# A change to a kernel

A Trainium2 kernel in raw Bass. Each change is traced through the code before it is run; then its result is given, and at the end why.

## The inputs

From the reference program:

~~~python
D_MODEL = 1024
BATCH = 1
SEQ = 256
DEPTH = 2
N_META = 16
CHUNK = 128
RET_HEADS = 8
RET_DK = D_MODEL // (2 * RET_HEADS)
RET_DV = 2 * RET_DK
SB_HEADS = 8
SB_DH = D_MODEL // (2 * SB_HEADS)
D_FF = ((8 * D_MODEL // 3 + 255) // 256) * 256
ROPE_BASE = 10000.0
EPS = 1e-6
COL_SIZES = [RET_HEADS * RET_DK, RET_HEADS * RET_DK, RET_HEADS * RET_DV, RET_HEADS * RET_DV,
             SB_HEADS * SB_DH, SB_HEADS * SB_DH, SB_HEADS * SB_DH, D_MODEL, D_MODEL]
D_IN = int(sum(COL_SIZES))
SPLITS = [int(s) for s in np.cumsum(COL_SIZES)[:-1]]
kernel_name = "hybrid_retention_stickbreaking_macaron"
_drawn_inputs = setup_inputs
def setup_inputs(seed: int = 0) -> dict:
    key = jax.random.key(seed)
    ks = jax.random.split(key, 20)
    f32 = jnp.float32
    def w(k, shape, fan_in):
        return jax.random.normal(k, shape, f32) * fan_in ** -0.5
    def gain(k, shape):
        return 1.0 + 0.01 * jax.random.normal(k, shape, f32)
    return {
        "x": jax.random.normal(ks[0], (BATCH, SEQ, D_MODEL), f32),
        "meta": jax.random.normal(ks[1], (N_META, D_MODEL), f32),
        "ffn1_norm": gain(ks[2], (DEPTH, D_MODEL)),
        "ffn1_w_gu": w(ks[3], (DEPTH, D_MODEL, 2 * D_FF), D_MODEL),
        "ffn1_w_down": w(ks[4], (DEPTH, D_FF, D_MODEL), D_FF),
        "mix_norm": gain(ks[5], (DEPTH, D_MODEL)),
        "w_in": w(ks[6], (DEPTH, D_MODEL, D_IN), D_MODEL),
        "ret_gn": gain(ks[7], (DEPTH, RET_HEADS * RET_DV)),
        "w_ret_proj": w(ks[8], (DEPTH, RET_HEADS * RET_DV, D_MODEL), RET_HEADS * RET_DV),
        "w_sb_proj": w(ks[9], (DEPTH, SB_HEADS * SB_DH, D_MODEL), SB_HEADS * SB_DH),
        "w_out": w(ks[10], (DEPTH, D_MODEL, D_MODEL), D_MODEL),
        "ffn2_norm": gain(ks[11], (DEPTH, D_MODEL)),
        "ffn2_w_gu": w(ks[12], (DEPTH, D_MODEL, 2 * D_FF), D_MODEL),
        "ffn2_w_down": w(ks[13], (DEPTH, D_FF, D_MODEL), D_FF),
        "final_norm": gain(ks[14], (D_MODEL,)),
    }
def setup_inputs(seed=0):
    import zlib
    import numpy as np
    out = dict(_drawn_inputs(seed))
    spreads = {}
    factors = {'ffn1_norm': 7.91, 'mix_norm': 5.114, 'ret_gn': 8.0, 'ffn2_norm': 8.0, 'final_norm': 5.756}
    for name, (base, spread) in spreads.items():
        noise = np.random.default_rng([zlib.crc32(name.encode()), seed]).standard_normal(out[name].shape)
        drawn = base * np.exp(spread * noise) if base else spread * noise
        out[name] = __import__('jax').numpy.asarray(drawn.astype(out[name].dtype))
    for name, factor in factors.items():
        out[name] = (out[name] * factor).astype(out[name].dtype)
    return out
~~~

## The kernel

This version passes the check below. Parts that the changes do not touch are left out, as marked.

~~~python
from contextlib import ExitStack
import concourse.bass as bass
import numpy as np
from concourse import mybir
F32 = mybir.dt.float32
F32R = mybir.dt.float32r
ALU = mybir.AluOpType
ACT = mybir.ActivationFunctionType
P = 128
D = 1024
DEPTH = 2
N_META = 16
SEQ = 256
T = N_META + SEQ
HEADS = 8
DK = 64
DV = 128
D_FF = 2816
EPS = 1e-6
DC = D // P
FC = D_FF // P
ITERS = FC // 2
BLOCKS = 8
# ... lines 24 to 39 stand in the diff
S_Y = 2 * U_Y
S_OUT = S_Y + len(Y_STEPS)
MIX = S_OUT + 8
OUT_BANKS = [6, 4, 0, 2]
OUT_AFTER = [None, 5, 6, 7]
PER_LAYER = 2 * FFN + MIX
UNITS = U_Y - U_V + len(Y_UNITS)
# ... lines 47 to 56 stand in the diff
            return ctx.enter_context(nc.sbuf_tensor(name, shape, dt))
        def sem(name):
            return ctx.enter_context(nc.semaphore(name))
        raw = sb("raw", [P, RING, PIECE])
        w_hi = sb("w_hi", [P, RING, PIECE], F32R)
        w_lo = sb("w_lo", [P, RING, PIECE], F32R)
        h = sb("h", [P, DC, T])
        xh = sb("xh", [P, DC, T], F32R)
        xl = sb("xl", [P, DC, T], F32R)
        gh = sb("gh", [P, FC, T], F32R)
# ... lines 67 to 80 stand in the diff
        gain = sb("gain", [P, 3 * DEPTH + 1, DC])
        gn_gain = sb("gn_gain", [P, DEPTH, HEADS])
        eps = sb("eps", [P, 1])
        scl = sb("scl", [P, 2, T])
        act = sb("act", [P, 2, T])
# ... lines 86 to 88 left out
        ssq = sb("ssq", [P, 2, T])
        ms = sb("ms", [P, T])
        r = sb("r", [P, T])
        dec = sb("dec", [P, SCORES])
        ro = sb("ro", [P, T])
        rs, rr = gv[:, 0, :], gv[:, 1, :]
        rs_hi, rs_lo = gh[:, MERGE_C, :], gl[:, MERGE_C, :]
        r_cos, r_sin = scl[:, 0, :], scl[:, 1, :]
        rn = xg[:, 1, 0, :]
        sa = ssq[:, :, :].rearrange("p a t -> p (a t)")[:, 0:SCORES]
# ... lines 99 to 108 stand in the diff
        def twice(ap, q0):
            return ap[:, q0:T].unsqueeze(1).to_broadcast([P, 2, T - q0])
        def pair(n, q0):
            return bank[:, n:n + 2, q0:T]
        def first_query(l):
            return N_META if isinstance(l, int) and l == DEPTH - 1 else 0
        def pair_of(keys, c):
# ... lines 116 to 121 stand in the diff
            return l * UNITS + (u - U_V + 1)
        def layers(eng, layer):
            with eng.Fori(0, DEPTH - 1) as l:
                layer(l)
            layer(DEPTH - 1)
        raw_ready = [sem(f"raw_ready{i}") for i in range(RING)]
        hi_ready, lo_ready, piece_done = sem("hi_ready"), sem("lo_ready"), sem("piece_done")
        gains_in, gn_gains_in, table_in, squares_in = sem("gains_in"), sem("gn_gains_in"), sem("table_in"), sem("squares_in")
        h_loaded = [sem(f"h_loaded{p}") for p in range(PAIRS)]
        pads_ready, masks_ready, out_stored = sem("pads_ready"), sem("masks_ready"), sem("out_stored")
        scaled_out, out_ready, last_out = sem("scaled_out"), sem("out_ready"), sem("last_out")
        h_new, x_scaled, xh_ready, x_ready = sem("h_new"), sem("x_scaled"), sem("xh_ready"), sem("x_ready")
        sq_ready, ssq_added, ssum_done = sem("sq_ready"), sem("ssq_added"), sem("ssum_done")
        ms_ready, rms_ready, r_ready = sem("ms_ready"), sem("rms_ready"), sem("r_ready")
        gate_scaled, gate_act, up_gated = sem("gate_scaled"), sem("gate_act"), sem("up_gated")
        g_val, gh_ready, g_ready = sem("g_val"), sem("gh_ready"), sem("g_ready")
        unit_evicted, swapped, rot_cos, rot_sin, rotated = sem("unit_evicted"), sem("swapped"), sem("rot_cos"), sem("rot_sin"), sem("rotated")
        r_rotary, v_summed = sem("r_rotary"), sem("v_summed")
        v_turned, v_ready, rg_ready, sig_ready = sem("v_turned"), sem("v_ready"), sem("rg_ready"), sem("sig_ready")
        ret_scores, ret_decayed, ret_o, ro_ready = sem("ret_scores"), sem("ret_decayed"), sem("ret_o"), sem("ro_ready")
        rs_ready, rs_split, ret_var = sem("rs_ready"), sem("rs_split"), sem("ret_var")
        ln_ready, rr_ready, rn_ready, gated, rh_ready, ret_ready = (sem("ln_ready"), sem("rr_ready"), sem("rn_ready"),
                                                                  sem("gated"), sem("rh_ready"), sem("ret_ready"))
# ... lines 145 to 150 stand in the diff
        def _(sp_):
            def load(j, n):
                sp_.dma_start(raw[:, j, :], stream[n]).then_inc(raw_ready[j], 16)
            def load_h(p):
                sp_.dma_start(h[:, 2 * p:2 * p + 2, :], h_in[:, 2 * p:2 * p + 2, :]).then_inc(h_loaded[p], 16)
            load(0, 0)
            load_h(1)
            load(1, 1)
            load_h(3)
# ... lines 160 to 166 stand in the diff
            sp_.dma_start(table[:, :], tables).then_inc(table_in, 16)
            sp_.dma_start(gn_gain[:, :, :], gn_gains).then_inc(gn_gains_in, 16)
            with sp_.Fori(2, DEPTH * PER_LAYER // RING) as i:
                for j in range(RING):
                    sp_.wait_ge(lo_ready, i * RING + (j - RING + 1))
                    load(j, i * RING + j)
            for p in (0, 1, 3, 2):
                if p < PAIRS - 1:
                    sp_.wait_ge(out_ready, p + 1)
                else:
                    sp_.wait_ge(last_out, 1)
                sp_.dma_start(h_out[:, 2 * p:2 * p + 2, :], h[:, 2 * p:2 * p + 2, N_META:T]).then_inc(out_stored, 16)
            sp_.wait_ge(out_stored, 16 * PAIRS)
        @block.gpsimd
# ... lines 181 to 198 stand in the diff
            pool.wait_ge(scaled_out, DC)
            pool.tensor_tensor(h[:, DC - 2:DC, N_META:T], h[:, DC - 2:DC, N_META:T], twice(r, N_META),
                               ALU.mult).then_inc(last_out, 1)
        @block.scalar
        def _(eng):
# ... lines 204 to 254 left out
            def mixer(l):
                base = l * PER_LAYER + FFN
                qf = first_query(l)
                for s in range(MIX):
# ... lines 259 to 266 left out
                    if s % 2 and u < U_V:
# ... lines 268 to 270 left out
                        for q in range(4):
                            a, b = 32 * q, 32 * (q ^ 1)
                            eng.activation(act[b:b + 32, :, q0:T], bank[a:a + 32, 2 * (u % 2):2 * (u % 2) + 2, q0:T],
                                           ACT.Copy).then_inc(swapped, 1)
                    k = s // 2 - 1 - U_SV
                    if s % 2 == 0 and 0 <= k < 2:
                        eng.wait_ge(v_turned, l * 6 + (4 + k + 1))
                        eng.activation(sv[:, 0:2, 256 * k:256 * k + 256],
                                       bank[:, 6, :].rearrange("p (i f) -> p i f", i=2), ACT.Copy).then_inc(v_ready, 1)
                        eng.activation(sv[0:TOK[2][1], 2, 256 * k:256 * k + 256],
                                       bank[0:TOK[2][1], 7, 0:256], ACT.Copy).then_inc(v_ready, 1)
                    if s % 2 and U_G <= u < U_SK:
# ... lines 283 to 297 stand in the diff
                    hd = (s - RET0 - 2) // 2
                    if (s - RET0) % 2 == 0 and 0 <= hd < HEADS:
                        eng.wait_ge(ret_var, l * HEADS + (hd + 1))
                        eng.activation(rr[:, qf:T], bank[:, 5, qf:T], ACT.Ln, bias=eps[:, 0:1]).then_inc(ln_ready, 1)
                        eng.wait_ge(ln_ready, l * HEADS + (hd + 1))
                        eng.activation(rr[:, qf:T], rr[:, qf:T], ACT.Exp, scale=-0.5).then_inc(rr_ready, 1)
                    hd = (s - SB0) // 2
                    if (s - SB0) % 2 == 0 and 0 <= hd < HEADS:
                        eng.wait_ge(z_done, l * HEADS + (hd + 1))
                        eng.activation(sa[:, qf:], bank[:, 6, qf:SCORES], ACT.Abs).then_inc(sa_step, 1)
                        eng.wait_ge(sa_step, l * 3 * HEADS + (3 * hd + 1))
                        eng.activation(sa[:, qf:], sa[:, qf:], ACT.Exp, scale=-1.0).then_inc(sa_step, 1)
                        eng.wait_ge(sa_step, l * 3 * HEADS + (3 * hd + 2))
# ... lines 311 to 317 stand in the diff
                    hd = (s - SB0 - 1) // 2
                    if (s - SB0) % 2 == 1 and 0 <= hd < HEADS:
                        eng.wait_ge(cum_done, l * HEADS + (hd + 1))
                        eng.activation(pa[:, qf:], bank[:, 6, qf:SCORES], ACT.Exp).then_inc(pa_ready, 1)
                    k = s - (SB0 + 2 * HEADS)
                    if 0 <= k < PAIRS:
                        for gate, unit in ((ga, U_GA[k]), (gb, U_GB + k)):
                            eng.wait_ge(unit_evicted, evicted(l, unit))
# ... lines 326 to 334 left out
            def layer(l):
                ffn(l, 0)
                mixer(l)
                ffn(l, 1)
# ... lines 339 to 352 left out
        def _(eng):
# ... lines 354 to 421 left out
            def mixer(l):
# ... lines 423 to 426 left out
                for s in range(MIX):
# ... lines 428 to 449 left out
                    if (s - RET0) % 2 == 1 and 0 <= hd < HEADS:
# ... lines 451 to 455 left out
                        eng.wait_ge(rg_ready, l * PAIRS + (hd // 2 + 1))
                        eng.scalar_tensor_tensor(rn[:, qf:T], rn[:, qf:T], gn_gain[:, bass.ds(l, 1), hd], rg[:, hd, qf:T],
                                                 ALU.mult, ALU.mult).then_inc(gated, 1)
                    hd = (s - RET0 - 4) // 2
                    if (s - RET0) % 2 == 0 and 0 <= hd < HEADS:
                        eng.wait_ge(rh_ready, l * HEADS + (hd + 1))
                        eng.tensor_tensor(gl[:, RET_C + hd, qf:T], rn[:, qf:T], gh[:, RET_C + hd, qf:T].bitcast(F32),
                                          ALU.subtract).then_inc(ret_ready, 1)
                    hd = (s - RET0 - 2) // 2
# ... lines 465 to 473 stand in the diff
                        eng.wait_ge(sp_made, l * 2 * HEADS + 2 * (hd + 1))
                        eng.tensor_tensor(sp_lo[:, qf:], sp[:, qf:], sp_hi[:, qf:].bitcast(F32), ALU.subtract).then_inc(sp_ready, 1)
                    hd = (s - SB0 - 4) // 2
                    if (s - SB0) % 2 == 0 and 0 <= hd < HEADS:
                        eng.wait_ge(sbh_ready, l * HEADS + (hd + 1))
                        c, f0 = SB_C + hd // 2, DK * (hd % 2)
                        eng.tensor_tensor(gl[f0:f0 + DK, c, qf:T], bank[f0:f0 + DK, 7, qf:T],
                                          gh[f0:f0 + DK, c, qf:T].bitcast(F32), ALU.subtract).then_inc(sb_ready, 1)
# ... lines 482 to 496 left out
                    if s % 2 and u < U_Y:
                        q0 = first_kept(u, qf)
                        res, rb = pair(2 * (u % 2), q0), twice(r, q0)
# ... lines 500 to 504 left out
                        elif u < U_SK or U_SV <= u < U_SV + 2:
                            if u == U_V:
                                eng.wait_ge(rot_sin, l * U_V + U_V)
                            if U_V < u <= U_G:
                                eng.wait_ge(v_turned, l * 6 + (u - U_V))
                            if U_G < u < U_SK:
                                eng.wait_ge(rg_ready, l * PAIRS + (u - U_G))
                            if u == U_SV:
                                eng.wait_ge(rg_ready, l * PAIRS + PAIRS)
                            if u == U_SV + 1:
# ... lines 515 to 525 stand in the diff
                        else:
                            dst, k = (ga, U_GA.index(u)) if u < U_GB else (gb, u - U_GB)
                            c = 2 * k
                            eng.tensor_tensor(dst[:, c:c + 2, q0:T], res, rb, ALU.mult).then_inc(unit_evicted, 1)
                    if S_Y <= s < S_OUT and Y_STEPS[s - S_Y][1] == "s":
                        j, _, k, _ = Y_STEPS[s - S_Y]
                        c = 2 * k
                        eng.wait_ge(sig_ready, l * 2 * PAIRS + (2 * k + 2))
                        eng.tensor_tensor(gb[:, c:c + 2, qf:T], pair(Y_BANKS[j % 3], qf), gb[:, c:c + 2, qf:T],
                                          ALU.mult).then_inc(unit_evicted, 1)
                        eng.wait_ge(unit_evicted, evicted(l, U_Y + j))
                        eng.tensor_tensor(ga[:, c:c + 2, qf:T], ga[:, c:c + 2, qf:T], gb[:, c:c + 2, qf:T],
                                          ALU.add).then_inc(y_merged, 1)
                        if s == S_OUT - 1:
                            merged_lo(k)
# ... lines 541 to 546 stand in the diff
                    if s % 2 == 0 and 0 <= k < 4:
                        n = TOK[2][1]
                        turned = bank[:, 4, :].rearrange("p (i m f) -> p i m f", i=2, m=2)
                        turned2 = bank[0:n, 5, 0:2 * P].rearrange("p (m f) -> p m f", m=2)
                        eng.wait_ge(v_turned, l * 6 + (k + 1))
                        if k:
                            eng.wait_ge(v_ready, l * 12 + 2 * k)
                        eng.tensor_reduce(vsum[:, 0:2, :], turned, mybir.AxisListType.X, ALU.add).then_inc(v_summed, 1)
                        eng.tensor_reduce(vsum[0:n, 2, :], turned2, mybir.AxisListType.X, ALU.add).then_inc(v_summed, 1)
                        eng.wait_ge(v_summed, l * 8 + 2 * (k + 1))
                        eng.scalar_tensor_tensor(rv[:, 0:2, 256 * k:256 * k + 256].rearrange("p i (m f) -> p i m f", m=2),
                                                 vsum[:, 0:2, :].unsqueeze(3).to_broadcast([P, 2, 2, P]), -1.0 / DV, turned,
                                                 ALU.mult, ALU.add).then_inc(v_ready, 1)
                        eng.scalar_tensor_tensor(rv[0:n, 2, 256 * k:256 * k + 256].rearrange("p (m f) -> p m f", m=2),
                                                 vsum[0:n, 2, :].unsqueeze(2).to_broadcast([n, 2, P]), -1.0 / DV, turned2,
# ... lines 562 to 573 stand in the diff
                ffn(l, 1)
            eng.memset(gv[:, :, :], 0.0).then_inc(g_ready, 1)
            eng.wait_ge(gains_in, 16)
            for p in range(PAIRS):
                eng.wait_ge(h_loaded[p], 16)
                scale_h(0, p, 0)
                if p == 0:
                    split_lo(0, 0)
                lo_of_h(0, p, 0)
                if p == 1:
                    split_lo(1, 1)
            split_lo(2, 2)
# ... lines 586 to 592 stand in the diff
            eng.wait_ge(scaled_out, DC)
            for p in range(PAIRS - 1):
                eng.tensor_tensor(h[:, 2 * p:2 * p + 2, N_META:T], h[:, 2 * p:2 * p + 2, N_META:T], twice(r, N_META),
                                  ALU.mult).then_inc(out_ready, 1)
        @block.tensor
        def _(pe):
            def use(n, slot, blocks, before=None):
                pe.wait_ge(lo_ready, n + 1)
                for b, (hi, lo, out, first, last) in enumerate(blocks):
# ... lines 602 to 607 left out
                    mm = pe.matmul(out, wl, hi, start=False, stop=last)
# ... lines 609 to 612 left out
            def sum_of_squares(rnd, q0, final=False):
# ... lines 614 to 616 left out
                mm = pe.matmul(bank[:, 4, q0:T], ones, ssq[:, 1, q0:T], start=False, stop=not final)
                if final:
                    pe.wait_ge(sq_ready, rnd * PAIRS + PAIRS)
                    pe.matmul(bank[:, 4, q0:T], ones, sqh[:, 0, q0:T], start=False, stop=False)
                    mm = pe.matmul(bank[:, 4, q0:T], ones, sqh[:, 1, q0:T], start=False, stop=True)
# ... lines 622 to 662 left out
            def turn_values(b):
                for m in range(2):
                    for j, (t0, n) in enumerate(TOK):
                        out = bank[0:n, b, 256 * j + P * m:256 * j + P * m + P] if j < 2 else bank[0:n, b + 1, P * m:P * m + P]
                        mm = pe.transpose(out, scl[:, m, t0:t0 + n], ident)
                mm.then_inc(v_turned, 1)
            def mixer(l):
                base = l * PER_LAYER + FFN
                rnd = l * 3 + 1
                qf = first_query(l)
                def piece(s, blocks, before=None):
# ... lines 674 to 688 stand in the diff
                    before = {}
                    if s == 2:
                        before[0] = lambda: sum_of_squares(rnd, 0)
                    hd = (s - SB0 - 2) // 2
                    if (s - SB0) % 2 == 0 and 0 <= hd < HEADS:
                        before[3] = lambda hd=hd: subtract_sums(hd)
                    if s < S_Y:
                        if s % 2 == 0 and 2 <= u < U_V + 2:
                            pe.wait_ge(rot_cos, l * U_V + (u - 1))
# ... lines 698 to 723 left out
                    for u0, cnt, first, b in ((U_V, 4, 0, 4), (U_SV, 2, 4, 6)):
                        k = s // 2 - 1 - u0
                        if s % 2 == 0 and 0 <= k < cnt:
                            if s == 2 * U_V + 2:
                                pe.wait_ge(squares_in, 32)
                            pe.wait_ge(unit_evicted, evicted(l, u0 + k))
# ... lines 730 to 745 stand in the diff
                        pe.wait_ge(rs_split, l * HEADS + (hd + 1))
                        pe.matmul(bank[:, 5, qf:T], ones_r, rs_hi[:, qf:T], start=True, stop=False)
                        pe.matmul(bank[:, 5, qf:T], ones_r, rs_lo[:, qf:T], start=False, stop=True).then_inc(ret_var, 1)
# ... lines 749 to 759 stand in the diff
                                           qz[:, hd // 2, hd % 2, q:T], start=(i == 0), stop=True, skip_group_check=True)
                        mm.then_inc(ret_scores, 1)
                    hd = (s - SB0 - 3) // 2
                    if (s - SB0) % 2 == 1 and 0 <= hd < HEADS:
# ... lines 764 to 791 stand in the diff
                ffn(l, 1)
            layers(pe, layer)
            sum_of_squares(3 * DEPTH, N_META, True)
def piece_stream(a):
    pieces = []
    def k_halves(w, c0, cols, halves=2):
        for half in range(halves):
            part = w[half * 4 * P:(half + 1) * 4 * P, c0:c0 + cols]
            pieces.append(part.reshape(4, P, cols).transpose(1, 0, 2).reshape(P, PIECE))
    def ffn(gu, down):
# ... lines 802 to 804 left out
        for q in range(QUADS):
            for c in range(ITERS - 2):
                part = down[c * 2 * P:(c + 1) * 2 * P, q * 4 * P:(q + 1) * 4 * P]
                pieces.append(part.reshape(2, P, 4, P).transpose(1, 2, 0, 3).reshape(P, PIECE))
            for half in range(2):
                part = down[(FC - 4) * P:, (q * 4 + half * 2) * P:(q * 4 + half * 2 + 2) * P]
# ... lines 811 to 824 left out
def constants():
    f = np.float32
    row = np.arange(P)
    freq = f(10000.0) ** (-np.arange(0, DK, 2, dtype=f) / f(DK))
    angle = (np.arange(T, dtype=f)[None, :] * freq[row % 32][:, None]).astype(f)
    sign = np.where(row % DK < DK // 2, -1.0, 1.0)[:, None]
# ... lines 831 to 842 stand in the diff
    from concourse.bass_utils import run_bass_kernel_spmd
    a = {k: np.asarray(v) for k, v in inputs.items()}
    tokens = np.concatenate([a["meta"], a["x"][0]], axis=0)
    norms = [n for l in range(DEPTH) for n in (a["ffn1_norm"][l], a["mix_norm"][l], a["ffn2_norm"][l])]
# ... lines 847 to 861 left out
~~~

## The check

Each version is built for the chip and then run in the instruction-level simulator with its race detector on. The run must end, and the outputs must be finite and agree with the reference within bounds. A version can fail by a data race, a semaphore race, a deadlock, NaN or inf, wrong values, a read of memory that it has not written, or a refusal by the build. The simulator fills memory that was never written with NaN and refuses most reads of bytes that still belong to an earlier tile.

## Change 1, to the kernel above

~~~diff
--- before.py
+++ after.py
@@ -24,16 +24,17 @@
 PIECE = BLOCKS * P
 RING = 4
 TOK = [(0, P), (P, P), (2 * P, T - 2 * P)]
-SEG = [0, T, T + (T - P)]
-SCORES = T + (T - P) + (T - 2 * P)
-KEYS = 4 * T + 3 * P - T
+TAIL, TAIL0 = T - 2 * P, 2 * P
+TILES = TOK[:2]
+SEG = [0, T]
+SCORES = T + (T - P)
 GU = 4 * ITERS
 QUADS = 2
 FFN = GU + QUADS * ITERS
 U_Q, U_K, U_V, U_G, U_SK, U_SV, U_GB, U_Y = 0, 2, 4, 8, 12, 14, 22, 26
-U_SQ = [16, 19]
-U_GA = [17, 18, 20, 21]
-W_IN_UNITS = [*range(12), 14, 15, 16, 17, 12, 18, 19, 13, *range(20, 26)]
+U_SQ = [16, 17]
+U_GA = [18, 19, 20, 21]
+W_IN_UNITS = [*range(12), 14, 15, 16, 17, 12, 13, *range(18, 26)]
 Y_UNITS = [("r", 0), ("r", 1), ("r", 2), ("s", 0), ("s", 1), ("s", 2), ("r", 3), ("s", 3)]
 Y_STEPS = [(j, kind, pr, half) for j, (kind, pr) in enumerate(Y_UNITS) for half in range(2 if kind == "r" else 1)]
 Y_BANKS = [0, 2, 4]
@@ -47,10 +48,12 @@
 PAIRS = DC // 2
 ADDS = PAIRS - 1
 RET0, SB0 = 24, 37
+RET_TAIL, SB_TAIL = 20, 36
 NEG = -2.0 ** 100
 C_COS, C_SIN, C_DECAY = 0, T, 2 * T
-C_ONES, C_IDENT, C_NEG, C_CUM, C_ALL = (P * i for i in range(5))
-SQUARES = 5 * P
+C_TAIL = C_DECAY + HEADS * T
+C_ONES, C_IDENT, C_NEG, C_CUM, C_ALL, C_NEG_TAIL, C_CUM_TAIL, C_LAST = (P * i for i in range(8))
+SQUARES = 8 * P
 def trunk(nc, stream, h_in, gains, gn_gains, tables, squares, h_out):
     with ExitStack() as ctx:
         def sb(name, shape, dt=F32):
@@ -67,14 +70,22 @@
         gl = sb("gl", [P, FC, T], F32R)
         RET_C, SB_C, MERGE_C = 0, 8, 12
         qz = sb("qz", [P, 4, 2, T])
-        rk = sb("rk", [P, KEYS])
+        rk = sb("rk", [P, 4 * T])
         rv = sb("rv", [P, 3, D])
         rg = sb("rg", [P, DC, T])
-        sk = sb("sk", [P, KEYS])
+        sk = sb("sk", [P, 4 * T])
+        sq1 = sb("sq1", [P, 2, T])
+        sqz_tail = sb("sqz_tail", [P, 2, 2, TAIL])
+        rv_tail = sb("rv_tail", [P, P])
+        sv_tail = sb("sv_tail", [P, P])
+        weight_tail = sb("weight_tail", [P, P])
+        sums_tail = sb("sums_tail", [P, P])
+        ro_tail = sb("ro_tail", [P, P])
+        so_tail = sb("so_tail", [P, P])
         sv = sb("sv", [P, 3, D // 2])
         ga = rg
         gb = rv[:, :, :].rearrange("p a b -> p (a b)")[:, 0:DC * T].rearrange("p (c t) -> p c t", t=T)
-        table = sb("table", [P, C_DECAY + HEADS * SCORES])
+        table = sb("table", [P, C_TAIL + P])
         square = sb("square", [P, C_NEG])
         square_r = sb("square_r", [P, SQUARES], F32R)
         vsum = sb("vsum", [P, 3, 2])
@@ -99,10 +110,15 @@
         sp = sqh[:, :, :].rearrange("p a t -> p (a t)")[:, 0:SCORES]
         sp_hi, sp_lo = (g[:, FC - 2:FC, :].rearrange("p a t -> p (a t)")[:, 0:SCORES] for g in (gh, gl))
         pa = xg[:, 0, :, :].rearrange("p a t -> p (a t)")[:, 0:SCORES]
+        key_tail = ssq[:, :, :].rearrange("p a t -> p (a t)")[:, 0:4 * P]
+        sa_tail, sp_tail = ms[:, 0:P], ms[:, P:2 * P]
+        sp_tail_hi, sp_tail_lo = (g[:, MERGE_C + 1, 0:P] for g in (gh, gl))
+        staged = rv[:, :, :].rearrange("p a b -> p (a b)")[:, 0:SQUARES - C_NEG]
         bank = ctx.enter_context(nc.psum_tensor("bank", [P, 8, 512], F32))
         cos, sin = table[:, C_COS:C_COS + T], table[:, C_SIN:C_SIN + T]
         ones, ident = (square[:, c:c + P] for c in (C_ONES, C_IDENT))
         ones_r, ident_r, neg_r, cum_r, allneg_r = (square_r[:, c:c + P] for c in (C_ONES, C_IDENT, C_NEG, C_CUM, C_ALL))
+        neg_tail_r, cum_tail_r, last_r = (square_r[:, c:c + P] for c in (C_NEG_TAIL, C_CUM_TAIL, C_LAST))
         bank67 = bank[:, 6:8, :].rearrange("p b c -> p (b c)")
         def strided_pair(c, step, n):
             return bank67[:, c:c + 2 * step].rearrange("p (i q) -> p i q", i=2)[:, :, 0:n]
@@ -116,6 +132,8 @@
             return keys[:, c * T:(c + 2) * T].rearrange("p (c t) -> p c t", t=T)
         def key_tile(keys, hd, t0):
             return keys[:, hd // 2 * T + t0:hd // 2 * T + t0 + P]
+        def tail_keys(keys):
+            return keys[:, :].rearrange("p (c t) -> p c t", t=T)[:, :, TAIL0:T].unsqueeze(2).to_broadcast([P, 4, HEADS, TAIL])
         def first_kept(u, qf):
             return 0 if U_K <= u < U_G or U_SK <= u < U_SV + 2 else qf
         def evicted(l, u):
@@ -145,6 +163,16 @@
         z_done, sa_step, sp_made, sp_ready = sem("z_done"), sem("sa_step"), sem("sp_made"), sem("sp_ready")
         cum_done, pa_ready = sem("cum_done"), sem("pa_ready")
         sbo_done, sbh_ready, sb_ready = sem("sbo_done"), sem("sbh_ready"), sem("sb_ready")
+        ret_tail_scores, ret_tail_decayed, ret_tail_o, ro_tail_ready = (sem("ret_tail_scores"), sem("ret_tail_decayed"),
+                                                                        sem("ret_tail_o"), sem("ro_tail_ready"))
+        z_tail_done, sa_tail_step, sp_tail_made, sp_tail_ready = (sem("z_tail_done"), sem("sa_tail_step"),
+                                                                  sem("sp_tail_made"), sem("sp_tail_ready"))
+        cum_tail_done, pa_tail_ready, sbo_tail_done, so_tail_ready = (sem("cum_tail_done"), sem("pa_tail_ready"),
+                                                                      sem("sbo_tail_done"), sem("so_tail_ready"))
+        key_tail_ready = sem("key_tail_ready")
+        rv_tail_in, sv_tail_in, sums_tail_ready = sem("rv_tail_in"), sem("sv_tail_in"), sem("sums_tail_ready")
+        ret_o_joined, sbo_joined, sa_joined, sq1_placed = (sem("ret_o_joined"), sem("sbo_joined"), sem("sa_joined"),
+                                                           sem("sq1_placed"))
         y_merged, yh_ready, y_ready = sem("y_merged"), sem("yh_ready"), sem("y_ready")
         block = ctx.enter_context(nc.Block())
         @block.sync
@@ -160,7 +188,7 @@
             load(2, 2)
             load(3, 3)
             sp_.dma_start(square[:, :], squares[:, 0:C_NEG]).then_inc(squares_in, 16)
-            sp_.dma_start(dec[:, 0:SQUARES - C_NEG], squares[:, C_NEG:SQUARES]).then_inc(squares_in, 16)
+            sp_.dma_start(staged, squares[:, C_NEG:SQUARES]).then_inc(squares_in, 16)
             for j in range(RING):
                 sp_.wait_ge(lo_ready, j + 1)
                 load(j, RING + j)
@@ -181,18 +209,34 @@
         def _(pool):
             pool.memset(eps[:, :], EPS).then_inc(pads_ready, 1)
             pool.memset(qz[:, :, :, :], 0.0).then_inc(pads_ready, 1)
-            pool.memset(rk[:, 4 * T:KEYS], 0.0).then_inc(pads_ready, 1)
-            pool.memset(sk[:, 4 * T:KEYS], 0.0).then_inc(pads_ready, 1)
-            pool.memset(rv[:, 2, :], 0.0).then_inc(pads_ready, 1)
-            pool.memset(sv[:, 2, :], 0.0).then_inc(pads_ready, 1)
+            pool.memset(sqz_tail[:, :, :, :], 0.0).then_inc(pads_ready, 1)
+            pool.memset(sv_tail[:, :], 0.0).then_inc(pads_ready, 1)
             def add_squares(rnd, p):
                 pool.wait_ge(sq_ready, rnd * PAIRS + (p + 1))
                 if p > 1:
                     pool.wait_ge(ssq_added, rnd * ADDS + (p - 1))
                 pool.tensor_tensor(ssq[:, :, :], ssq[:, :, :], sqh[:, :, :], ALU.add).then_inc(ssq_added, 1)
-            with pool.Fori(0, 3 * DEPTH) as rnd:
-                for p in range(1, PAIRS):
-                    add_squares(rnd, p)
+            def layer(l):
+                for i in range(3):
+                    if i == 2:
+                        place_queries(l)
+                    for p in range(1, PAIRS):
+                        add_squares(l * 3 + i, p)
+            def place_keys(keys):
+                pool.tensor_copy(key_tail.rearrange("p (c h t) -> p c h t", c=4, h=HEADS), tail_keys(keys)).then_inc(key_tail_ready, 1)
+            def place_queries(l):
+                qf = first_query(l)
+                pool.wait_ge(ssum_done, l * 3 + 2)
+                pool.wait_ge(rotated, l * U_V + U_V)
+                place_keys(rk)
+                pool.wait_ge(ret_tail_scores, l + 1)
+                pool.wait_ge(unit_evicted, evicted(l, U_SK + 1))
+                place_keys(sk)
+                pool.wait_ge(unit_evicted, evicted(l, U_SQ[1]))
+                pool.wait_ge(ret_scores, l * HEADS + HEADS)
+                for i, f0 in enumerate((0, DK)):
+                    pool.tensor_copy(qz[f0:f0 + DK, 2:4, i, qf:T], sq1[f0:f0 + DK, :, qf:T]).then_inc(sq1_placed, 1)
+            layers(pool, layer)
             for p in range(1, PAIRS - 1):
                 add_squares(3 * DEPTH, p)
             pool.wait_ge(r_ready, 3 * DEPTH + 1)
@@ -283,15 +327,42 @@
                         eng.wait_ge(unit_evicted, evicted(l, u))
                         c = 2 * (u - U_G)
                         eng.activation(rg[:, c:c + 2, qf:T], scl[:, :, qf:T], ACT.Silu).then_inc(rg_ready, 1)
+                    if s == RET_TAIL:
+                        eng.wait_ge(v_ready, l * 12 + 8)
+                        for hd in range(HEADS):
+                            eng.dma_start(rv_tail[TAIL * hd:TAIL * hd + TAIL, :],
+                                          rv[0:TAIL, 2, hd * DV:(hd + 1) * DV]).then_inc(rv_tail_in, 16)
+                    if s == RET_TAIL + 2:
+                        eng.wait_ge(ret_tail_o, l + 1)
+                        eng.activation(ro_tail[:, :], bank[:, 5, P:2 * P], ACT.Copy).then_inc(ro_tail_ready, 1)
                     if s == RET0:
                         eng.preload_act_table_set("natural_log_exp_and_others")
+                    if s == SB_TAIL - 2:
+                        eng.wait_ge(v_ready, l * 12 + 12)
+                        for hd in range(HEADS):
+                            f0 = DK * (hd % 2)
+                            eng.dma_start(sv_tail[TAIL * hd:TAIL * hd + TAIL, f0:f0 + DK],
+                                          sv[0:TAIL, 2, hd * DK:(hd + 1) * DK]).then_inc(sv_tail_in, 16)
+                    if s == SB_TAIL:
+                        eng.wait_ge(z_tail_done, l + 1)
+                        eng.activation(sa_tail, bank[:, 7, 0:P], ACT.Abs).then_inc(sa_tail_step, 1)
+                        eng.wait_ge(sa_tail_step, 3 * l + 1)
+                        eng.activation(sa_tail, sa_tail, ACT.Exp, scale=-1.0).then_inc(sa_tail_step, 1)
+                        eng.wait_ge(sa_tail_step, 3 * l + 2)
+                        eng.activation(sa_tail, sa_tail, ACT.Ln, bias=1.0).then_inc(sa_tail_step, 1)
+                    if s == SB_TAIL + 2:
+                        eng.wait_ge(cum_tail_done, l + 1)
+                        eng.activation(weight_tail[:, :], bank[:, 7, 0:P], ACT.Exp).then_inc(pa_tail_ready, 1)
+                    if s == SB_TAIL + 3:
+                        eng.wait_ge(sbo_tail_done, l + 1)
+                        eng.activation(so_tail[:, :], bank[:, 7, 2 * P:3 * P], ACT.Copy).then_inc(so_tail_ready, 1)
                     hd = (s - RET0 - 3) // 2
                     if (s - RET0) % 2 == 1 and 0 <= hd < HEADS:
                         eng.wait_ge(gated, l * HEADS + (hd + 1))
                         eng.activation(gh[:, RET_C + hd, qf:T], rn[:, qf:T], ACT.Copy).then_inc(rh_ready, 1)
                     hd = (s - RET0 - 1) // 2
                     if (s - RET0) % 2 == 1 and 0 <= hd < HEADS:
-                        eng.wait_ge(ret_o, l * HEADS + (hd + 1))
+                        eng.wait_ge(ret_o_joined, l * HEADS + (hd + 1))
                         eng.activation(ro[:, qf:T], bank[:, 5, qf:T], ACT.Copy).then_inc(ro_ready, 1)
                         eng.activation(rs[:, qf:T], bank[:, 5, qf:T], ACT.Square).then_inc(rs_ready, 1)
                         eng.activation(rs_hi[:, qf:T], bank[:, 5, qf:T], ACT.Square).then_inc(rs_ready, 1)
@@ -311,7 +382,7 @@
                         eng.activation(sa[:, qf:], sa[:, qf:], ACT.Ln, bias=1.0).then_inc(sa_step, 1)
                     hd = (s - SB0 - 3) // 2
                     if (s - SB0) % 2 == 1 and 0 <= hd < HEADS:
-                        eng.wait_ge(sbo_done, l * HEADS + (hd + 1))
+                        eng.wait_ge(sbo_joined, l * HEADS + (hd + 1))
                         f0 = DK * (hd % 2)
                         eng.activation(gh[f0:f0 + DK, SB_C + hd // 2, qf:T], bank[f0:f0 + DK, 7, qf:T],
                                        ACT.Copy).then_inc(sbh_ready, 1)
@@ -465,9 +536,22 @@
                     if (s - RET0) % 2 == 0 and 0 <= hd < HEADS:
                         eng.wait_ge(rs_ready, l * 2 * HEADS + 2 * (hd + 1))
                         eng.tensor_tensor(rs_lo[:, qf:T], rs[:, qf:T], rs_hi[:, qf:T].bitcast(F32), ALU.subtract).then_inc(rs_split, 1)
+                    if s == SB_TAIL + 1:
+                        eng.wait_ge(sa_tail_step, 3 * l + 3)
+                        for whole_or_hi in (sp_tail, sp_tail_hi):
+                            eng.scalar_tensor_tensor(whole_or_hi, bank[:, 7, 0:P], 0.0, sa_tail, ALU.max, ALU.add).then_inc(sp_tail_made, 1)
+                        eng.wait_ge(sp_tail_made, 2 * l + 2)
+                        eng.tensor_tensor(sp_tail_lo, sp_tail, sp_tail_hi.bitcast(F32), ALU.subtract).then_inc(sp_tail_ready, 1)
+                    if s == SB_TAIL + 2:
+                        eng.wait_ge(cum_tail_done, l + 1)
+                        eng.tensor_copy(sums_tail[3 * P // 4:P, :], bank[3 * P // 4:P, 7, P:2 * P]).then_inc(sums_tail_ready, 1)
+                        eng.wait_ge(sums_tail_ready, l + 1)
                     hd = (s - SB0 - 1) // 2
                     if (s - SB0) % 2 == 1 and 0 <= hd < HEADS:
                         eng.wait_ge(sa_step, l * 3 * HEADS + 3 * (hd + 1))
+                        eng.tensor_tensor(sa[3 * P // 4:P, SCORES - TAIL:], sa[3 * P // 4:P, SCORES - TAIL:],
+                                          sums_tail[3 * P // 4:P, TAIL * hd:TAIL * hd + TAIL], ALU.add).then_inc(sa_joined, 1)
+                        eng.wait_ge(sa_joined, l * HEADS + (hd + 1))
                         for whole_or_hi in (sp, sp_hi):
                             eng.scalar_tensor_tensor(whole_or_hi[:, qf:], bank[:, 6, qf:SCORES], 0.0, sa[:, qf:],
                                                      ALU.max, ALU.add).then_inc(sp_made, 1)
@@ -515,11 +599,20 @@
                                 eng.wait_ge(v_turned, l * 6 + 5)
                             eng.tensor_tensor(scl[:, :, q0:T], res, rb, ALU.mult).then_inc(unit_evicted, 1)
                         elif u in U_SQ:
-                            k = U_SQ.index(u)
-                            eng.wait_ge(ret_scores, l * HEADS + 4 * (k + 1))
-                            for i, f0 in enumerate((0, DK)):
-                                mm = eng.scalar_tensor_tensor(qz[f0:f0 + DK, 2 * k:2 * k + 2, i, q0:T], res[f0:f0 + DK], DK ** -0.5,
-                                                              rb[f0:f0 + DK], ALU.mult, ALU.mult)
+                            def scaled_queries(dst, rows, cols):
+                                n = cols.stop - cols.start
+                                return eng.scalar_tensor_tensor(dst, bank[rows, 2 * (u % 2):2 * (u % 2) + 2, cols], DK ** -0.5,
+                                                                r[rows, cols].unsqueeze(1).to_broadcast([rows.stop - rows.start, 2, n]),
+                                                                ALU.mult, ALU.mult)
+                            if u == U_SQ[0]:
+                                eng.wait_ge(ret_scores, l * HEADS + 4)
+                                for i, f0 in enumerate((0, DK)):
+                                    mm = scaled_queries(qz[f0:f0 + DK, 0:2, i, q0:T], slice(f0, f0 + DK), slice(q0, T))
+                            else:
+                                eng.wait_ge(pads_ready, 4)
+                                for i, f0 in enumerate((0, DK)):
+                                    scaled_queries(sqz_tail[f0:f0 + DK, :, i, :], slice(f0, f0 + DK), slice(TAIL0, T))
+                                mm = scaled_queries(sq1[:, :, q0:T], slice(0, P), slice(q0, T))
                             mm.then_inc(unit_evicted, 1)
                         elif u < U_SV:
                             eng.tensor_tensor(pair_of(sk, 2 * (u - U_SK)), res, rb, ALU.mult).then_inc(unit_evicted, 1)
@@ -541,6 +634,21 @@
                     if s >= S_OUT and s % 2:
                         p = (s - S_OUT) // 2
                         update_h(l * 3 + 2, p, OUT_BANKS[p], 1.0, qf)
+                    hd = (s - RET0 - 1) // 2
+                    if (s - RET0) % 2 == 1 and 0 <= hd < HEADS:
+                        if hd == 0:
+                            eng.wait_ge(ro_tail_ready, l + 1)
+                        eng.wait_ge(ret_o, l * HEADS + (hd + 1))
+                        eng.tensor_tensor(bank[:, 5, TAIL0:T], bank[:, 5, TAIL0:T], ro_tail[:, TAIL * hd:TAIL * hd + TAIL],
+                                          ALU.add).then_inc(ret_o_joined, 1)
+                    hd = (s - SB0 - 3) // 2
+                    if (s - SB0) % 2 == 1 and 0 <= hd < HEADS:
+                        if hd == 0:
+                            eng.wait_ge(so_tail_ready, l + 1)
+                        eng.wait_ge(sbo_done, l * HEADS + (hd + 1))
+                        f0 = DK * (hd % 2)
+                        eng.tensor_tensor(bank[f0:f0 + DK, 7, TAIL0:T], bank[f0:f0 + DK, 7, TAIL0:T],
+                                          so_tail[f0:f0 + DK, TAIL * hd:TAIL * hd + TAIL], ALU.add).then_inc(sbo_joined, 1)
                     for n in [] if s == MIX - 2 else [s - 1, s] if s == MIX - 1 else [s]:
                         split_lo(base + (n + RING), (FFN + n) % RING)
                     k = s // 2 - 1 - U_V
@@ -562,12 +670,16 @@
                                                  ALU.mult, ALU.add).then_inc(v_ready, 1)
                     hd = (s - RET0) // 2
                     if (s - RET0) % 2 == 0 and 0 <= hd < HEADS:
-                        c = C_DECAY + hd * SCORES
+                        c = C_DECAY + hd * T
                         if hd:
                             eng.wait_ge(ret_o, l * HEADS + hd)
                         eng.wait_ge(ret_scores, l * HEADS + (hd + 1))
-                        eng.tensor_tensor(dec[:, qf:], bank[:, 4, qf:SCORES], table[:, c + qf:c + SCORES],
-                                          ALU.mult).then_inc(ret_decayed, 1)
+                        eng.tensor_tensor(dec[:, qf:T], bank[:, 4, qf:T], table[:, c + qf:c + T], ALU.mult).then_inc(ret_decayed, 1)
+                        eng.tensor_tensor(dec[:, T:SCORES], bank[:, 4, T:SCORES], table[:, c:c + T - P], ALU.mult).then_inc(ret_decayed, 1)
+                    if s == RET_TAIL:
+                        eng.wait_ge(ret_tail_scores, l + 1)
+                        eng.tensor_tensor(weight_tail[:, :], bank[:, 5, 0:P], table[:, C_TAIL:C_TAIL + P],
+                                          ALU.mult).then_inc(ret_tail_decayed, 1)
             def layer(l):
                 ffn(l, 0)
                 mixer(l)
@@ -586,7 +698,7 @@
             split_lo(3, 3)
             eng.wait_ge(squares_in, 32)
             eng.tensor_copy(square_r[:, 0:C_NEG], square[:, :]).then_inc(masks_ready, 1)
-            eng.tensor_copy(square_r[:, C_NEG:], dec[:, 0:SQUARES - C_NEG]).then_inc(masks_ready, 1)
+            eng.tensor_copy(square_r[:, C_NEG:], staged).then_inc(masks_ready, 1)
             layers(eng, layer)
             norm_factor(3 * DEPTH, N_META)
             eng.wait_ge(r_ready, 3 * DEPTH + 1)
@@ -674,15 +786,15 @@
                     use(base + s, (FFN + s) % RING, blocks, before)
                 def subtract_sums(hd):
                     pe.wait_ge(sp_ready, l * HEADS + (hd + 1))
-                    n = TOK[2][1]
                     for part in (sp_hi, sp_lo):
-                        def add_sum(out, weights, summed):
-                            return pe.matmul(out, weights, summed, start=False, stop=True, skip_group_check=True)
-                        add_sum(bank[:, 6, qf:SCORES], cum_r, part[:, qf:])
-                        add_sum(bank[:, 6, P:SEG[1]], allneg_r, part[:, SEG[1]:SEG[2]])
-                        mm = add_sum(strided_pair(SEG[1] - n, T - P, n), allneg_r,
-                                     part[:, SEG[2]:SCORES].unsqueeze(1).to_broadcast([P, 2, n]))
+                        pe.matmul(bank[:, 6, qf:SCORES], cum_r, part[:, qf:], start=False, stop=True, skip_group_check=True)
+                        mm = pe.matmul(bank[:, 6, P:T], allneg_r, part[:, T:SCORES], start=False, stop=True, skip_group_check=True)
                     mm.then_inc(cum_done, 1)
+                def tail_scores(b, queries):
+                    for c in range(4):
+                        mm = pe.matmul(bank[:, b, 2 * TAIL * c:2 * TAIL * (c + 1)].rearrange("p (i q) -> p i q", i=2),
+                                       key_tail[:, P * c:P * (c + 1)], queries(c), start=(c == 0), stop=True, skip_group_check=True)
+                    return mm
                 first_unit(rnd, lambda half, before: piece(half, k_half(xh, xl, half, 0, qf), before), 0, 0)
                 for s in range(2, MIX):
                     u = s // 2
@@ -730,16 +842,27 @@
                             if k:
                                 pe.wait_ge(v_ready, l * 12 + 2 * (first + k))
                             turn_values(b)
+                    if s == RET_TAIL:
+                        pe.wait_ge(pads_ready, 4)
+                        pe.wait_ge(key_tail_ready, 2 * l + 1)
+                        pe.wait_ge(v_ready, l * 12 + 8)
+                        tail_scores(5, lambda c: qz[:, c, :, TAIL0:T]).then_inc(ret_tail_scores, 1)
+                    if s == RET_TAIL + 2:
+                        pe.wait_ge(ret_tail_decayed, l + 1)
+                        pe.wait_ge(rv_tail_in, (l + 1) * HEADS * 16)
+                        pe.matmul(bank[:, 5, P:2 * P], rv_tail[:, :], weight_tail[:, :], start=True, stop=True).then_inc(ret_tail_o, 1)
                     hd = (s - RET0 - 1) // 2
                     if (s - RET0) % 2 == 1 and 0 <= hd < HEADS:
-                        pe.wait_ge(ret_decayed, l * HEADS + (hd + 1))
+                        pe.wait_ge(ret_decayed, l * 2 * HEADS + 2 * (hd + 1))
                         if hd:
                             pe.wait_ge(ln_ready, l * HEADS + hd)
-                        for i, (t0, cnt) in enumerate(TOK):
+                        else:
+                            pe.wait_ge(ro_tail_ready, l + 1)
+                        for i, (t0, _) in enumerate(TILES):
                             q = max(t0, qf)
                             c = SEG[i] + q - t0
                             mm = pe.matmul(bank[:, 5, q:T], rv[:, i, hd * DV:(hd + 1) * DV],
-                                           dec[:, c:c + T - q], start=(i == 0), stop=(i == 2))
+                                           dec[:, c:c + T - q], start=(i == 0), stop=(i == 1))
                         mm.then_inc(ret_o, 1)
                     hd = (s - RET0 - 2) // 2
                     if (s - RET0) % 2 == 0 and 0 <= hd < HEADS:
@@ -749,11 +872,8 @@
                     hd = (s - RET0) // 2
                     if (s - RET0) % 2 == 0 and 0 <= hd < HEADS:
                         if hd == 0:
-                            pe.wait_ge(pads_ready, 6)
                             pe.wait_ge(masks_ready, 2)
-                            pe.wait_ge(rotated, l * U_V + U_V)
-                            pe.wait_ge(v_ready, l * 12 + 8)
-                        for i, (t0, cnt) in enumerate(TOK):
+                        for i, (t0, _) in enumerate(TILES):
                             q = max(t0, qf)
                             c = SEG[i] + q - t0
                             mm = pe.matmul(bank[:, 4, c:c + T - q], key_tile(rk, hd, t0),
@@ -764,28 +884,46 @@
                         pe.wait_ge(pa_ready, l * HEADS + (hd + 1))
                         if hd:
                             pe.wait_ge(sb_ready, l * HEADS + hd)
-                        for i, (t0, cnt) in enumerate(TOK):
+                        else:
+                            pe.wait_ge(so_tail_ready, l + 1)
+                        for i, (t0, _) in enumerate(TILES):
                             q = max(t0, qf)
                             c = SEG[i] + q - t0
                             mm = pe.matmul(bank[:, 7, q:T], sv[:, i, hd // 2 * P:(hd // 2 + 1) * P],
-                                           pa[:, c:c + T - q], start=(i == 0), stop=(i == 2))
+                                           pa[:, c:c + T - q], start=(i == 0), stop=(i == 1))
                         mm.then_inc(sbo_done, 1)
                     hd = (s - SB0) // 2
                     if (s - SB0) % 2 == 0 and 0 <= hd < HEADS:
-                        if hd == 0:
-                            pe.wait_ge(v_ready, l * 12 + 12)
-                        else:
+                        if hd:
                             pe.wait_ge(pa_ready, l * HEADS + hd)
-                        for i, (t0, cnt) in enumerate(TOK):
+                        if hd == 4:
+                            pe.wait_ge(sq1_placed, 2 * l + 2)
+                        for i, (t0, _) in enumerate(TILES):
                             q = max(t0, qf)
                             c = SEG[i] + q - t0
                             pe.matmul(bank[:, 6, c:c + T - q], key_tile(sk, hd, t0),
                                       qz[:, hd // 2, hd % 2, q:T], start=(i == 0), stop=True, skip_group_check=True)
                         pe.matmul(strided_pair(0, T, P), ident_r[:, :],
                                   neg_r[:, :].unsqueeze(1).to_broadcast([P, 2, P]),
-                                  start=False, stop=True, skip_group_check=True)
-                        pe.matmul(bank[:, 6, SEG[2]:SCORES], ident_r[:, :], neg_r[:, 0:TOK[2][1]],
                                   start=False, stop=True, skip_group_check=True).then_inc(z_done, 1)
+                    if s == SB_TAIL:
+                        pe.wait_ge(unit_evicted, evicted(l, U_SQ[1]))
+                        pe.wait_ge(key_tail_ready, 2 * l + 2)
+                        pe.wait_ge(v_ready, l * 12 + 12)
+                        tail_scores(7, lambda c: qz[:, c, :, TAIL0:T] if c < 2 else sqz_tail[:, c - 2, :, :])
+                        pe.matmul(bank[:, 7, 0:P], ident_r[:, :], neg_tail_r, start=False, stop=True,
+                                  skip_group_check=True).then_inc(z_tail_done, 1)
+                    if s == SB_TAIL + 1:
+                        pe.wait_ge(sp_tail_ready, l + 1)
+                        for i, part in enumerate((sp_tail_hi, sp_tail_lo)):
+                            pe.matmul(bank[:, 7, 0:P], cum_tail_r, part, start=False, stop=True, skip_group_check=True)
+                            mm = pe.matmul(bank[:, 7, P:2 * P], last_r, part, start=(i == 0), stop=True, skip_group_check=True)
+                        mm.then_inc(cum_tail_done, 1)
+                    if s == SB_TAIL + 3:
+                        pe.wait_ge(pa_tail_ready, l + 1)
+                        pe.wait_ge(sums_tail_ready, l + 1)
+                        pe.wait_ge(sv_tail_in, (l + 1) * HEADS * 16)
+                        pe.matmul(bank[:, 7, 2 * P:3 * P], sv_tail[:, :], weight_tail[:, :], start=True, stop=True).then_inc(sbo_tail_done, 1)
             def layer(l):
                 ffn(l, 0)
                 mixer(l)
@@ -831,12 +969,16 @@
     tables = [np.cos(angle), sign * np.sin(angle)]
     for hd in range(HEADS):
         log_gamma = np.log(1.0 - 2.0 ** (-5.0 - hd))
-        for t0, _ in TOK:
-            diff = np.arange(T - t0)[None, :] - row[:, None]
-            tables.append(np.where(diff >= 0, np.exp(log_gamma * np.maximum(diff, 0)), 0.0) * DK ** -0.5)
+        diff = np.arange(T)[None, :] - row[:, None]
+        tables.append(np.where(diff >= 0, np.exp(log_gamma * np.maximum(diff, 0)), 0.0) * DK ** -0.5)
     key, query = row[:, None], row[None, :]
+    same_head = key // TAIL == query // TAIL
+    log_gammas = np.log(1.0 - 2.0 ** (-5.0 - row // TAIL))[:, None]
+    tables.append(np.where(same_head & (key <= query), np.exp(log_gammas * np.maximum(query - key, 0)), 0.0) * DK ** -0.5)
     squares = [np.full((P, P), 1.0 / P), np.eye(P), np.where(key >= query, NEG, 0.0),
-               np.where(key >= query, -1.0, 0.0), np.full((P, P), -1.0)]
+               np.where(key >= query, -1.0, 0.0), np.full((P, P), -1.0),
+               np.where(same_head & (key < query), 0.0, NEG), np.where(same_head & (key >= query), -1.0, 0.0),
+               np.where(query == P - 1, 1.0, 0.0) + np.zeros((P, P))]
     return [np.ascontiguousarray(np.concatenate(x, axis=1), dtype=f) for x in (tables, squares)]
 def kernel(**inputs):
     import concourse.bacc as bacc
~~~

### Trace

1. The hunks, in order.
   - Constants: third key tile removed, SCORES 704 − 144 − 144 = 416, units reordered (SQ at 16, 17; GA at 18 to 21), tail offsets, SQUARES = 8·P.
   - Buffers: rk and sk shrink; sq1, sqz_tail, rv_tail, sv_tail, weight_tail, sums_tail, ro_tail and so_tail are added. The table is 10T + 128.
   - Views: key_tail on ssq, sa_tail and sp_tail on ms, sp_tail_hi/lo on gh/gl chunk 13, staged on rv.
   - New semaphores. SP loads `staged`.
   - Pool: four memsets, place_keys, place_queries.
   - ACT: sixteen DMAs per layer, tail activations on banks 5 and 7, waits on the joined semaphores.
   - DVE: tail softplus, sums_tail copy, sa join, query scaling, joins into banks 5 and 7, dec in two parts, tail decay.
   - PE: tail_scores, tail matmuls in banks 5 and 7, two-tile loops.
   - Host tables.

2. Does the unit order match? W_IN_UNITS gives 16→12, 17→13, and 18..25 unchanged, 26 entries. The ga writes come at s = 37, 39, 41, 43. Chunks 6 and 7 are written at 43, and `gated` of head 7 reads rg at s = 41, before DVE's wait on `rh_ready` of head 7 at s = 42, which ACT raises only after it has waited for `gated`. That holds.

3. Do the constants match? Tables are 2T + 8T + 128 columns, which is C_TAIL + P. Eight squares match offsets 0 to 7. For tile 1, diff starts again at zero, so `table[:, c:c + T - P]` is right. Staged is 768 columns of rv, copied by DVE before DVE's own first rv write.

4. Is pads_ready complete? Pool increments it four times, and PE and DVE wait for 4. The ACT DMA into sv_tail at s = 34 has no wait of its own. It waits v_ready +12, which needs v_turned from PE at s = 30 and 32, after PE's `pads_ready, 4` at s = 20. The memset is ordered first.

5. Is key_tail free? Pool waits ssum_done l*3+2, so the squares of the mixer's round are consumed. 512 of 544 columns are used. The rk copy precedes the s = 20 scores; the sk copy waits ret_tail_scores. sa overlaps it, but ACT writes sa after z_done of head 0 (s = 37), which PE issues after its s = 36 tail matmuls. No overlap.

6. Tail scores: output columns 32c + 16i + q are head 2c + i; each row group h holds the 16 keys of pair c. `start=(c == 0)` relies on the first matmul clearing the bank's bits so that c = 1..3 overwrite. Masks keep same-head entries. rv_tail is waited at 128(l+1), eight DMAs of 16. The retention tail: bank 5 columns 0:128 are consumed (ret_tail_decayed) before `start=True` on 128:256. Sound.

7. Queries: u = 17 writes sqz_tail (shape [64, 2, 16]) and sq1 from banks 2 and 3. PE waits its eviction at s = 36. Pool then waits ret_scores 8(l+1) and fills qz 2:4; PE head 4 at s = 45 waits sq1_placed 2l+2. Pool issues this before the adds of round l*3+2, whose squares come only at the mixer's output, so no cycle appears.

8. Bank 7 at SB_TAIL, s = 36. Four score matmuls, the first with start, then the mask added with start=False. Bits for columns 0:128 are set and the data is z + mask. ACT and DVE produce sp_tail hi and lo.

9. At s = 37, trip by trip: does accumulation survive the second region?
   - i = 0, part hi: `pe.matmul(bank[:, 7, 0:P], cum_tail_r, part, start=False, ...)` adds onto z. Then `pe.matmul(bank[:, 7, P:2 * P], last_r, part, start=(i == 0), ...)` runs with start=True. The Trainium skill's "PSUM — Partial Sum Buffer" states that such a matmul clears the written bits of the whole 2 KiB bank over the quadrants it writes, data kept. All four quadrants are written, so columns 0:128 now have clear bits.
   - i = 1, part lo: the matmul on 0:P has start=False and finds clear bits, so it overwrites. Columns 0:128 become only the cumulative sum of the lo parts. z, the mask and the hi sums are gone. Columns 128:256 still have their bits and accumulate properly.

10. Consequence. `eng.activation(weight_tail[:, :], bank[:, 7, 0:P], ACT.Exp)` takes exp of values near zero, so every weight is about 1, in masked and cross-head positions also. `bank[:, 7, 2 * P:3 * P]` becomes a sum over 64 value rows per feature, where the right weights total at most one. so_tail is then added to bank 7 columns 256:272 for every head, in both layers. The last 16 tokens are wrong by several times the branch's size. Everything is finite, and no build check touches it.

11. A second place: after cum_tail_done, ACT reads bank 7 columns 0:P on all partitions, and DVE reads `bank[3 * P // 4:P, 7, P:2 * P]`. Both wait on the same semaphore, and nothing orders one after the other. The same skill page says that reads by two engines of one bank and quadrant collide when simultaneous. DVE first has to pass rs_lo of head 6, and ACT then has three sa activations before its tail Exp, so overlap depends on timing. It is possible, not certain.

12. Remaining joins. sums_tail row 127 carries the column sum and rows 96 to 126 carry zero; cum_r and allneg_r spread it to both tiles. `ret_o_joined` and `sbo_joined` are counted 8 per layer, and PE's next head waits ln_ready or sb_ready, which follow them. ret_decayed is counted 16 per layer. These close.

13. Weighing: the overwrite in step 9 happens on every schedule, in both layers. The read-read bank overlap of step 11 is only possible. Forecast: the run ends with finite but wrong values for the last tokens.

Verdict before the run: it gives wrong values (chance of passing: 5 in 100).

### Result

The version failed with a data race.

~~~text
PsumBankConflict: PSUM bank conflict (core 0): Activation READ(bank) and the earlier DVE READ(bank) both use PSUM bank 7, partitions 96-127, and nothing orders them: the earlier instruction is DVE instruction #288 and engine Activation is only synchronized with DVE instructions through #284.
Prior Instruction I-2258 : DVE TensorCopy wait:S[cum_tail_done]>=1 out=[dt.float32@sums_tail_set+12288:[[128, 32], [1, 128]]] in=[dt.float32@bank_set+396928:[[4096, 32], [1, 128]]]  update:S[sums_tail_ready]++1
Current Instruction I-637 : ACT Activation wait:S[cum_tail_done]>=1 out=[dt.float32@weight_tail_set:[[128, 128], [1, 128]]] in=[dt.float32@bank_set+3584:[[4096, 128], [1, 128]], 0, 1, 0] func=ActivationFunctionType.Exp  update:S[pa_tail_ready]++1
~~~

## Trying a fix

Step 11 found it: I-637, the tail `ACT.Exp`, and I-2258, filling `sums_tail`, both wait only for `cum_tail_done` >= 1 and share bank 7, partitions 96-127. The repair tried here orders them. Step 9's `start=(i == 0)` is a second fault and is mended too.

~~~diff
--- before.py
+++ after.py
@@ -353,4 +353,5 @@
                     if s == SB_TAIL + 2:
                         eng.wait_ge(cum_tail_done, l + 1)
+                        eng.wait_ge(sums_tail_ready, l + 1)
                         eng.activation(weight_tail[:, :], bank[:, 7, 0:P], ACT.Exp).then_inc(pa_tail_ready, 1)
                     if s == SB_TAIL + 3:
@@ -918,5 +919,5 @@
                         for i, part in enumerate((sp_tail_hi, sp_tail_lo)):
                             pe.matmul(bank[:, 7, 0:P], cum_tail_r, part, start=False, stop=True, skip_group_check=True)
-                            mm = pe.matmul(bank[:, 7, P:2 * P], last_r, part, start=(i == 0), stop=True, skip_group_check=True)
+                            mm = pe.matmul(bank[:, 7, P:2 * P], last_r, part, start=False, stop=True, skip_group_check=True)
                         mm.then_inc(cum_tail_done, 1)
                     if s == SB_TAIL + 3:
~~~

The Exp now follows the copy through `sums_tail_ready`, once per layer. The copy needs only `cum_tail_done` and DVE's earlier work, so a cycle is unlikely, though left-out waits stay unseen. The first tail score matmul clears bank 7's bits, so the hi sum in `P:2 * P` overwrites, the lo sum adds, and columns `0:P` keep their scores. The main risk is a later fault in the joins or the second layer that the early stop hid. Chance of passing: 82 in 100.

The patched version passed the check.

The pass confirms that the two reads are now ordered and that the outputs hold; the patched version was not run on a chip. The wait cures the fault, giving up only the freedom of the tail Exp to start before the copy and the DVE work in front of it are done, while the tail design stays. Neither hunk was run alone, so the need for `start=False` is not proven by a run. The forecast's "a cycle is unlikely" rested partly on left-out lines; this run ended without a deadlock.

## Why change 1 failed

The Trainium skill's "PSUM — Partial Sum Buffer" decides both. Two engines on one bank and quadrant must be ordered, reads against reads included. Before the change, bank 7 went from ACT's copy to DVE's subtract through `sbh_ready`.

On a chip the page reports a `PSUM_COLLISION` and mostly wrong data whenever such reads overlap in time; whether they would here is not run.

For the second fault, a start clears the whole bank's bits in its quadrants.

The trace in hindsight. Step 11 found the right pair, but called the conflict "possible, not certain", and step 13 ranked it below the overwrite. A collision on a chip needs overlap in time; the check's race detector needs only that nothing orders the reads, which step 11 itself had noted. The detector also stopped the run at s = 38, before wrong values could be compared at its end.

Step 11's timing argument could not excuse the pair either: the ACT `sa` activations and the DVE `rs_lo` it mentions establish no order between the two reads.

Step 9 remains sound by the skill page, and the patched version no longer has that fault. No run shows the wrong values, since the failing run stopped first and the patched version cured both faults at once. Step 10's size of the error is likewise not run.

Step 1 also misstates a count. `SCORES` was T + (T - P) + (T - 2 * P) = 272 + 144 + 16 = 432, and removing the third tile takes off 16, which gives 416. The total 416 is right, but "704 − 144 − 144" is not how the code reaches it.

To carry over. When one semaphore releases two engines, compare the PSUM bank and partitions of what each then touches, reads included and whatever the columns. If they share a bank and quadrant, a wait or a chain of waits must order one after the other, and a race detector needs no overlap in time to refuse the pair.
